# A change to a kernel

A Trainium2 kernel in Tile for eight cores. Each change is traced through the code before it is run; then its result is given, and at the end why.

## The inputs

From the reference program:

~~~python
D_MODEL = 1024
BATCH = 1
SEQ = 1024
DEPTH = 1
CHUNK = 64
MIX_WIDTH = D_MODEL
POOL_WIDTH = MIX_WIDTH // 2
POOL_WINDOWS = (2, 4, 8, 16)
POOL_GROUPS = len(POOL_WINDOWS)
POOL_GROUP_DIM = POOL_WIDTH // POOL_GROUPS
HGRN_WIDTH = MIX_WIDTH - POOL_WIDTH
HGRN_EXPAND = 128
HGRN_HEADS = HGRN_WIDTH // HGRN_EXPAND
HGRN_DK = HGRN_EXPAND
HGRN_DV = HGRN_WIDTH // HGRN_HEADS
IN_COLS = POOL_WIDTH + 4 * HGRN_WIDTH
D_FF = 2816
CONV_WIDTH = 3
LN_EPS = 1e-5
RMS_EPS = 1e-6
ALPHA = (2.0 * DEPTH) ** 0.25
BETA = (8.0 * DEPTH) ** -0.25
kernel_name = "hymba_pool_hgrn2_deepnorm_block"
_first_inputs = setup_float32
_narrow_inputs = setup_float32
~~~

The reference program's inputs, by name, type and shape, before any split over the cores:

~~~text
x: bfloat16 [1, 1024, 1024]
w_in: bfloat16 [1, 1024, 2560]
pool_w: bfloat16 [1, 4, 128, 128]
pool_scale: bfloat16 [1, 512]
hgrn_lb: bfloat16 [2, 512]
hgrn_gnorm: bfloat16 [1, 128]
w_out: bfloat16 [1, 1024, 1024]
ln1_g: bfloat16 [1, 1024]
ln1_b: bfloat16 [1, 1024]
w_up: bfloat16 [1, 1024, 5632]
conv_w: bfloat16 [1, 3, 5632]
conv_b: bfloat16 [1, 5632]
w_down: bfloat16 [1, 2816, 1024]
ln2_g: bfloat16 [1, 1024]
ln2_b: bfloat16 [1, 1024]
~~~

## The kernel

This version passes the check below. Parts that the changes do not touch are left out, as marked.

~~~python
import numpy as np
import ml_dtypes
from concourse import mybir
import concourse.bass as bass
from concourse.kernels.custom_comms.mesh import tile_mesh_allgather_device, tile_mesh_alltoall_device
A = mybir.ActivationFunctionType
O = mybir.AluOpType
BF = mybir.dt.bfloat16
F32 = mybir.dt.float32
U16 = mybir.dt.uint16
ds = bass.ds
G8 = [list(range(8))]
ALPHA = 2.0 ** 0.25
# ... lines 14 to 22 left out
    def span(lo, hi):
        return ((tau > lo) & (tau <= hi)).astype(np.float32)
    r8 = (tt // 8) * 8 + 3
    mats = [np.eye(128, dtype=np.float32), span(r8, tt) - span(tt, r8)]
    masks = [((tau // 8 == tt // 8) & (tau <= tt)).astype(np.float32)]
    for H in (8, 16, 32, 64):
        s0 = (tt // (2 * H)) * 2 * H
        r = s0 + H - 1
        mats.append(np.where(tt > r, span(r, tt), span(tt, r)))
        masks.append(((tau >= s0) & (tau <= r) & (tt > r)).astype(np.float32))
    mats.append((tau <= tt).astype(np.float32))
    mats.append((tau > tt).astype(np.float32))
    return np.concatenate(mats + masks, axis=1).astype(ml_dtypes.bfloat16)
NMAT = 8
def _core_consts():
    out = np.zeros((8, 128, 5 * 128), np.float32)
    t = np.arange(128)
    for c in range(8):
        h, j = c // 2, c % 2
        w = WINDOWS[h]
        tau, tt = t[:, None], t[None, :]
        band = ((tau <= tt) & (tau > tt - w)).astype(np.float32)
        diag = band / w - np.eye(128)
        first = band / np.minimum(tt + 1, w) - np.eye(128)
        cross = ((tau - 128) > tt - w).astype(np.float32) / w
        halo = np.zeros((128, 128), np.float32)
        halo[:16] = cross[112:]
        out[c, :, 0:128] = first if j == 0 else diag
        out[c, :, 128:256] = diag
        out[c, :, 256:384] = cross
        out[c, :, 384:512] = 0.0 if j == 0 else halo
        out[c, :, 512:640] = halo
    return out.astype(ml_dtypes.bfloat16)
def _flags():
    f = np.zeros((8, 128, 2), np.float32)
    for c in range(8):
        f[c, :, 0] = c % 2
    return f
def kernel(tc, ins, outs):
    nc = tc.nc
    V, S, G, T = nc.vector, nc.scalar, nc.gpsimd, nc.tensor
    D = nc.sync
    pid = nc.partition_id()
    h = nc.snap(pid // 2)
    j = nc.snap(pid % 2)
    x, w_in = ins["x"], ins["w_in"]
    gc_d = nc.inline_tensor(_global_consts(), name="gconst")
    cc_d = nc.inline_tensor(_core_consts(), name="cconst")
    fl_d = nc.inline_tensor(_flags(), name="fconst")
    from contextlib import ExitStack
    with ExitStack() as es:
        cp = es.enter_context(tc.sbuf_pool(name="cp", bufs=1))
        wp = es.enter_context(tc.sbuf_pool(name="wp", bufs=2))
        ps = es.enter_context(tc.psum_pool(name="ps", bufs=1))
        xin = [cp.tile([128, 2, 1024], BF, name=f"xin{w}") for w in range(2)]
        xh = [cp.tile([16, 1024], BF, name=f"xh{w}") for w in range(2)]
        gcst = cp.tile([128, (NMAT + NLEV) * 128], BF, name="gcst")
        w_f = cp.tile([128, 8, 128], BF, name="w_f")
        w_qg = cp.tile([128, 8, 256], BF, name="w_qg")
        w_ix = cp.tile([128, 8, 256], BF, name="w_ix")
        lbB = cp.tile([128, 2, 128], BF, name="lbB")
        prm = cp.tile([10, 128], BF, name="prm")
        flg = cp.tile([128, 2], F32, name="flg")
        ccst = cp.tile([128, 5 * 128], BF, name="ccst")
        pw = cp.tile([128, 128], BF, name="pw")
        cw = cp.tile([8, 352], BF, name="cw")
        w_out = cp.tile([128, 8, 512], BF, name="w_outt")
        xres = cp.tile([128, 2, 512], BF, name="xres")
        w_up = cp.tile([128, 2, 8, 352], BF, name="w_upt")
        rowB = cp.tile([128, 4, 512], BF, name="rowB")
        w_dn = cp.tile([128, 8, 3, 512], BF, name="w_dnt")
        wiv = w_in[0].rearrange("(k p) n -> p k n", p=128)
        def load_win(dst, base):
            D.dma_start(out=dst, in_=wiv[:, :, ds(h * 128 + base, 128)])
        def load_x(w):
            for b in range(2):
                D.dma_start(out=xin[w][:, b], in_=x[0, ds(j * 256 + 512 * w + 128 * b, 128), :])
        warm = cp.tile([1, 8], F32, name="warm")
        V.memset(warm[:], 0.0)
        S.preload_act_table_set("natural_log_exp_and_others")
# ... lines 103 to 124 stand in the diff
        def bulk_load(out, in_, lag=2):
            i_ = D.dma_start(out=out, in_=in_)
            if len(bulk) >= lag:
                tc.add_manual_dep(i_.ins, bulk[-lag].ins.name, mybir.DependencyInfo(mybir.DependencyClass.Sync, mybir.DependencyReason.DATA), reason="pace bulk loads")
            bulk.append(i_)
        wov = ins["w_out"][0].rearrange("(k p) n -> p k n", p=128)
        for k in range(0, 8, 2):
            bulk_load(w_out[:, k:k + 2], wov[:, k:k + 2, ds(j * 512, 512)])
        for w in range(2):
            for jj in range(2):
                D.dma_start(out=xres[64 * jj:64 * jj + 64, w, :], in_=x[0, ds(h * 64 + 512 * w + 256 * jj, 64), ds(j * 512, 512)])
        wuv = ins["w_up"][0].rearrange("(k p) n -> p k n", p=128)
        for k in range(0, 8, 2):
            for part in range(2):
                bulk_load(w_up[:, part, k:k + 2], wuv[:, k:k + 2, ds(pid * 352 + 2816 * part, 352)])
        for part in range(2):
            D.dma_start(out=cw[4 * part:4 * part + 3, :], in_=ins["conv_w"][0, :, ds(pid * 352 + 2816 * part, 352)])
            D.dma_start(out=cw[4 * part + 3:4 * part + 4, :], in_=ins["conv_b"][:, ds(pid * 352 + 2816 * part, 352)])
        for k, nm in enumerate(("ln1_g", "ln1_b")):
            bulk_load(rowB[:, k, :], ins[nm][:, ds(j * 512, 512)].to_broadcast([128, 512]))
        wdv = ins["w_down"][0].rearrange("(r f) n -> f r n", f=352)
        def late_loads(after):
            bulk.append(after)
            bulk.append(after)
            for r in range(0, 8, 2):
                for m in range(3):
                    n = 128 if m < 2 else 96
                    bulk_load(w_dn[:n, r:r + 2, m, :], wdv[128 * m:128 * m + n, r:r + 2, ds(j * 512, 512)])
            for k, nm in enumerate(("ln2_g", "ln2_b")):
                bulk_load(rowB[:, 2 + k, :], ins[nm][:, ds(j * 512, 512)].to_broadcast([128, 512]))
        def mat(k, n=1):
            return gcst[:, k * 128:(k + n) * 128]
        ident = mat(0)
        ones_t = cp.tile([128, 128], BF, name="ones_t")
        V.memset(ones_t[:], 1.0)
        ones_m = ones_t[:]
# ... lines 161 to 168 stand in the diff
            pw_ = ps.tile([128, 512], F32, name="pwarm", tag="u", bufs=3)
            for _ in range(n):
                T.matmul(pw_[:].rearrange("p (a b) -> p a b", a=4), lhsT=ones_m, rhs=ones_m.unsqueeze(1).to_broadcast([128, 4, 128]), start=True, stop=True)
        def bc2(ap):
            return ap.unsqueeze(1).to_broadcast([128, 2, 128])
        lr_ = cp.tile([128, 4, 128], F32, name="lrow")
        lbr = cp.tile([128, 2, 128], F32, name="lbr")
# ... lines 176 to 183 stand in the diff
            V.tensor_scalar(out=lw_[:, 0], in0=lr_[:, 0], scalar1=-1.0, scalar2=40.0, op0=O.mult, op1=O.min)
            S.activation(out=lr_[:, 2], in_=lr_[:, 1], func=A.Exp)
            S.activation(out=lw_[:, 1], in_=lw_[:, 0], func=A.Exp)
            S.activation(out=lr_[:, 3], in_=lr_[:, 2], func=A.Ln, bias=1.0)
# ... lines 188 to 197 stand in the diff
            V.tensor_copy(out=prmT[:, lo:hi], in_=pp[:, lo:hi])
        cwT = cp.tile([128, 24], F32, name="cwT")
        def conv_params():
            pp = ps.tile([128, 24], BF, name="ppc", tag="m", bufs=1)
            for m in range(3):
                n = 128 if m < 2 else 96
                T.transpose(pp[0:n, 8 * m:8 * m + 8], cw[:, 128 * m:128 * m + n], ident[0:8, 0:8])
            V.tensor_copy(out=cwT[:, 0:16], in_=pp[:, 0:16])
            V.tensor_copy(out=cwT[0:96, 16:24], in_=pp[0:96, 16:24])
        def cvp(m, part, k):
            n = 128 if m < 2 else 96
            return cwT[0:n, 8 * m + 4 * part + k:8 * m + 4 * part + k + 1]
        st_state = {}
        def stage1(w, res):
            xT = wp.tile([128, 8, 272], BF, name="xT")
            for b in range(2):
                pt = ps.tile([128, 8, 128], BF, name="pt", tag="s1", bufs=4)
                for k in range(8):
                    T.transpose(pt[:, k, :], xin[w][:, b, 128 * k:128 * k + 128], ident)
                V.tensor_copy(out=xT[:, 0:4, 16 + 128 * b:144 + 128 * b], in_=pt[:, 0:4])
# ... lines 218 to 292 stand in the diff
                pes.append(pe)
                if bank < 3:
                    for b in range(2):
                        T.matmul(pe[:, :, b, :], lhsT=lh[:, b], rhs=mat(2 * bank, 2).rearrange("p (l t) -> p l t", l=2), start=True, stop=True)
                else:
                    for b in range(2):
                        T.matmul(pe[:, 0, b, :], lhsT=lh[:, b], rhs=mat(6), start=True, stop=True)
# ... lines 300 to 321 stand in the diff
            V.tensor_tensor(out=x8k[:], in0=kT[:], in1=E[:, 0, 256:512], op=O.mult)
            lev = [(x8k, x8q)]
            for li, H in enumerate((8, 16, 32, 64)):
                X = wp.tile([128, 256], BF, name=f"X{H}", bufs=1)
                Ev = E[:, 1 + li // 2, 256 * (li % 2):256 * (li % 2) + 256].rearrange("p (n s i) -> p n s i", s=2, i=H)
                Xv = X[:].rearrange("p (n s i) -> p n s i", s=2, i=H)
                V.tensor_tensor(out=Xv[:, :, 0], in0=kT[:].rearrange("p (n s i) -> p n s i", s=2, i=H)[:, :, 0], in1=Ev[:, :, 0], op=O.mult)
                V.tensor_tensor(out=Xv[:, :, 1], in0=q2[:].rearrange("p (n s i) -> p n s i", s=2, i=H)[:, :, 1], in1=Ev[:, :, 1], op=O.mult)
                lev.append((X, X))
            qP = wp.tile([128, 256], BF, name="qP", bufs=1)
            V.tensor_tensor(out=qP[:], in0=q2[:], in1=E[:, 3, 0:256], op=O.mult)
            kS = wp.tile([128, 128], BF, name="kS", bufs=1)
# ... lines 334 to 340 stand in the diff
            for l in range(NLEV):
                a_, b_ = lev[l]
                for b in range(2):
                    T.matmul(pls[l // 2][:, l % 2, b], lhsT=a_[:, 128 * b:128 * b + 128], rhs=b_[:, 128 * b:128 * b + 128], start=True, stop=True)
            p2 = pls[2][:, 1, 0]
            T.matmul(p2, lhsT=kS[:], rhs=qP[:, 128:256], start=True, stop=True)
            for l in range(NLEV):
# ... lines 348 to 354 stand in the diff
            for k in range(8):
                T.matmul(pg[:], lhsT=w_qg[:, k, 128:256], rhs=xT[:, k, 16:272], start=k == 0, stop=k == 7)
            gc_ = wp.tile([128, 256], F32, name="gc_", bufs=1)
            V.tensor_scalar(out=gc_[:], in0=pg[:], scalar1=-40.0, scalar2=None, op0=O.max)
            S.activation(out=gc_[:], in_=gc_[:], func=A.Exp, scale=-1.0)
            S.activation(out=gc_[:], in_=gc_[:], func=A.Ln, bias=1.0)
# ... lines 361 to 371 stand in the diff
                    T.matmul(pxp[:, b], lhsT=xT[:, k, 16 + 128 * b:144 + 128 * b], rhs=w_ix[:, k, 128:256], start=k == 0, stop=k == 7)
            pxh = ps.tile([16, 128], F32, name="pxh", tag="s1", bufs=4)
            for k in range(8):
                T.matmul(pxh[:], lhsT=xT[:, k, 0:16], rhs=w_ix[:, k, 128:256], start=k == 0, stop=k == 7)
            xp = wp.tile([128, 2, 128], BF, name="xp", bufs=1)
# ... lines 377 to 383 stand in the diff
            T.matmul(pd[:, 1], lhsT=xp[:, 1], rhs=ccst[:, 128:256], start=True, stop=False)
# ... lines 385 to 398 stand in the diff
            sin = wp.tile([128, 128], BF, name="sin")
            dd = wp.tile([128, 1], F32, name="dd")
            if w == 0:
                V.tensor_scalar(out=sin[:], in0=s0, scalar1=flg[:, 0:1], scalar2=None, op0=O.mult)
            else:
                ss = st_state["S"]
                V.scalar_tensor_tensor(out=dd[:], in0=sv2[:, 0, 128:129], scalar=-1.0, in1=sv2[:, 0, 129:130], op0=O.add, op1=O.add)
# ... lines 406 to 411 stand in the diff
            T.matmul(po[:, 128:256], lhsT=v[:, 1], rhs=P[:, 1], start=True, stop=False)
            T.matmul(po[:, 128:256], lhsT=v[:, 0], rhs=P2[:], start=False, stop=False)
# ... lines 414 to 428 stand in the diff
            res["y", w] = yrv
            if w == 0:
                V.tensor_tensor(out=dd[:], in0=sv2[:, 1, 128:129], in1=sv2[:, 1, 129:130], op=O.add)
# ... lines 432 to 441 stand in the diff
            tile_mesh_allgather_device(tc, sr[:], sv[:], "R p f -> S p R f", replica_groups=G8, stream="n")
            yield
            pr = wp.tile([128, 2, 2], F32, name=f"pr{nm}")
            V.tensor_copy(out=pr[:], in_=sr[:, ds(2 * h, 2), :])
            q = wp.tile([128, 8], F32, name=f"nq{nm}")
            V.tensor_tensor(out=q[:, 0:2], in0=pr[:, 0], in1=pr[:, 1], op=O.add)
            V.tensor_tensor(out=q[:, 2:3], in0=pr[:, 0, 0:1], in1=pr[:, 1, 0:1], op=O.subtract)
            V.tensor_tensor(out=q[:, 3:4], in0=q[:, 2:3], in1=q[:, 2:3], op=O.mult)
            V.scalar_tensor_tensor(out=q[:, 4:5], in0=q[:, 3:4], scalar=0.5, in1=q[:, 1:2], op0=O.mult, op1=O.add)
            V.tensor_scalar(out=q[:, 5:6], in0=q[:, 0:1], scalar1=0.5, scalar2=None, op0=O.mult)
            S.activation(out=q[:, 6:7], in_=q[:, 4:5], func=A.Ln, scale=0.5, bias=eps[:, 1:2])
            S.activation(out=q[:, 7:8], in_=q[:, 6:7], func=A.Exp, scale=-0.5)
            zn = wp.tile([128, 512], BF, name=f"zn{nm}")
            V.tensor_scalar(out=zn[:], in0=z[:], scalar1=q[:, 5:6], scalar2=q[:, 7:8], op0=O.subtract, op1=O.mult)
# ... lines 456 to 469 stand in the diff
            for k in range(4):
                T.transpose(pz[:, k], zn[:, 128 * k:128 * k + 128], ident)
            for k in range(4):
                if k % 2 == 0:
                    V.tensor_scalar(out=hs[:, k], in0=pz[:, k], scalar1=prmT[:, 2 + k:3 + k], scalar2=prmT[:, 6 + k:7 + k], op0=O.mult, op1=O.add)
                else:
                    S.activation(out=hs[:, k], in_=pz[:, k], func=A.Identity, scale=prmT[:, 2 + k:3 + k], bias=prmT[:, 6 + k:7 + k])
            hT = wp.tile([128, 8, 4, 128], BF, name="hT", tag="big8")
            tile_mesh_allgather_device(tc, hT[:].rearrange("p r k t -> p r (k t)"), hs[:].rearrange("p k t -> p (k t)"), "R p f -> S p R f", replica_groups=G8, stream="h")
            hr = wp.tile([128, 512], BF, name="hr", bufs=1)
            G.tensor_tensor(out=hr[:], in0=zn[:], in1=rowB[:, 0], op=O.mult)
            hr2 = wp.tile([128, 512], F32, name="hr2")
            G.tensor_tensor(out=hr2[:], in0=hr[:], in1=rowB[:, 1], op=O.add)
            res["h", w] = hT
            res["r", w] = hr2
            yield
        tails = {}
# ... lines 487 to 496 stand in the diff
                    pu = ps.tile([128, 512], F32, name="pu", tag="u", bufs=3)
                    for kt in range(8):
                        c_, k = kt // 4, kt % 4
# ... lines 500 to 505 stand in the diff
                    else:
                        G.tensor_copy(out=u[:n, 0:2], in_=tails[m, part][:n, :])
                    S.copy(out=u[:n, 2:514], in_=pu[:n, :])
                    if w == 0:
                        tl = cp.tile([128, 2], BF, name=f"tl{m}{part}")
                        G.tensor_copy(out=tl[:n, :], in_=u[:n, 512:514])
                        tails[m, part] = tl
# ... lines 513 to 552 stand in the diff
            ob = wp.tile([128, 512], BF, name="ob")
            V.tensor_tensor(out=ob[:], in0=o1[:], in1=rowB[:, 3], op=O.add)
            oall = wp.tile([128, 8, 512], BF, name="oall", tag="big8")
            tile_mesh_allgather_device(tc, oall[:], ob[:], "R p f -> S p R f", replica_groups=G8, stream="o")
            for jj in range(2):
                dst = outs[0][0, 512 * w + 256 * jj:512 * w + 256 * jj + 256, :].rearrange("(b i) (c n) -> i b c n", b=4, c=2)
                D.dma_start(out=dst, in_=oall[64 * jj:64 * jj + 64].rearrange("p (b c) n -> p b c n", c=2))
            yield
        res = {}
        gens = {}
        stages = {1: stage1, 2: stage2, 3: stage3, 4: stage4}
        def adv(st, w, n=1):
            if (st, w) not in gens:
                gens[st, w] = stages[st](w, res)
            if isinstance(n, str):
                while next(gens[st, w]) != n:
                    pass
            else:
                for _ in range(n):
# ... lines 572 to 603 stand in the diff
~~~

## The check

Each version is built for the chip and then run in the instruction-level simulator with its race detector on. The run must end, and the outputs must be finite and agree with the reference within bounds. A version can fail by a data race, a semaphore race, a deadlock, NaN or inf, wrong values, a read of memory that it has not written, or a refusal by the build. The simulator fills memory that was never written with NaN and refuses most reads of bytes that still belong to an earlier tile. Tile gives a tile its slot at its first write; tiles of one tag take their slots in the order in which the code first writes them, while other ready work may be reordered; a deadlock over slots is found when the kernel is built.

## Change 1, to the kernel above

~~~diff
--- before.py
+++ after.py
@@ -103,22 +103,22 @@
         S.activation(out=warm[:, 0:2], in_=warm[:, 2:4], func=A.Exp)
         D.dma_start(out=gcst[:, 0:128], in_=gc_d[:, 0:128])
         load_x(0)
+        D.dma_start(out=xh[0][:], in_=x[0, ds(j * 240, 16), :])
         S.dma_start(out=lbB[:], in_=ins["hgrn_lb"][:, ds(h * 128, 128)].unsqueeze(0).to_broadcast([128, 2, 128]))
         load_win(w_f[:], 1024)
         load_win(w_ix[:, :, 0:128], 1536)
         load_win(w_qg[:, :, 0:128], 512)
         D.dma_start(out=gcst[:, 128:1024], in_=gc_d[:, 128:1024])
+        load_x(1)
+        D.dma_start(out=xh[1][:], in_=x[0, ds(j * 256 + 496, 16), :])
         load_win(w_qg[:, :, 128:256], 2048)
         D.dma_start(out=gcst[:, 1024:], in_=gc_d[:, 1024:])
         load_win(w_ix[:, :, 128:256], 0)
-        D.dma_start(out=xh[0][:], in_=x[0, ds(j * 240, 16), :])
         D.dma_start(out=prm[0:1, :], in_=ins["hgrn_gnorm"][:, :])
         D.dma_start(out=prm[1:2, :], in_=ins["pool_scale"][:, ds(h * 128, 128)])
         D.dma_start(out=flg[:], in_=fl_d[ds(pid, 1), :, :].rearrange("o p f -> (o p) f"))
         D.dma_start(out=ccst[:], in_=cc_d[ds(pid, 1), :, :].rearrange("o p f -> (o p) f"))
         D.dma_start(out=pw[:], in_=ins["pool_w"][0, ds(h, 1), :, :].rearrange("o p f -> (o p) f"))
-        load_x(1)
-        D.dma_start(out=xh[1][:], in_=x[0, ds(j * 256 + 496, 16), :])
         D.dma_start(out=prm[2:6, :], in_=ins["ln1_g"][0, ds(j * 512, 512)].rearrange("(k p) -> k p", p=128))
         D.dma_start(out=prm[6:10, :], in_=ins["ln1_b"][0, ds(j * 512, 512)].rearrange("(k p) -> k p", p=128))
         bulk = []
@@ -161,8 +161,6 @@
         def mask(l):
             return gcst[:, (NMAT + l) * 128:(NMAT + l + 1) * 128].bitcast(U16).unsqueeze(1).to_broadcast([128, 2, 128])
         eps = cp.tile([128, 3], F32, name="eps")
-        one_f = cp.tile([1, 1], F32, name="one_f")
-        V.memset(one_f[:], 1.0)
         V.memset(eps[:, 0:1], 1e-6)
         V.memset(eps[:, 1:2], 1e-5)
         def dense(n):
@@ -176,8 +174,6 @@
         lw_ = cp.tile([128, 3, 128], F32, name="lw_")
         lbRow, omlRow = lbr[:, 0], lbr[:, 1]
         prmT = cp.tile([128, 12], F32, name="prmT")
-        lq = cp.tile([128, 1], F32, name="lq")
-        l1mlb = lq[:, 0:1]
         def lb_rows():
             V.tensor_tensor(out=lr_[:, 0], in0=lbB[:, 1], in1=lbB[:, 0], op=O.subtract)
             V.tensor_scalar(out=lr_[:, 1], in0=lr_[:, 0], scalar1=40.0, scalar2=None, op0=O.min)
@@ -188,10 +184,6 @@
             S.activation(out=lw_[:, 2], in_=lw_[:, 1], func=A.Ln, bias=1.0)
             S.activation(out=lbr[:, 0], in_=lr_[:, 3], func=A.Exp, scale=-1.0)
             S.activation(out=lbr[:, 1], in_=lw_[:, 2], func=A.Exp, scale=-1.0)
-        def lb_col():
-            pc = ps.tile([128, 1], F32, name="pc", tag="m", bufs=1)
-            T.matmul(pc[:], lhsT=lw_[0:1, 2, :], rhs=one_f[0:1, :], start=True, stop=True)
-            V.tensor_scalar(out=lq[:], in0=pc[:], scalar1=-1.0, scalar2=None, op0=O.mult)
         def params(lo, hi):
             pp = ps.tile([128, 16], BF, name="pp", tag="m", bufs=1)
             T.transpose(pp[:, 0:hi], prm[0:hi, :], ident[0:hi, 0:hi])
@@ -218,75 +210,56 @@
                 S.copy(out=xT[:, 4:8, 16 + 128 * b:144 + 128 * b], in_=pt[:, 4:8])
                 if w == 0 and b == 0:
                     lb_rows()
+            pth = ps.tile([128, 8, 16], BF, name="pth", tag="s1", bufs=4)
+            for k in range(8):
+                T.transpose(pth[:, k, :], xh[w][:, 128 * k:128 * k + 128], ident[0:16, 0:16])
+            V.tensor_copy(out=xT[:, :, 0:16], in_=pth[:])
             yield "xT"
             pf = ps.tile([128, 2, 128], F32, name="pf", tag="s1", bufs=4)
             for b in range(2):
                 for k in range(8):
                     T.matmul(pf[:, b], lhsT=xT[:, k, 16 + 128 * b:144 + 128 * b], rhs=w_f[:, k], start=k == 0, stop=k == 7)
-            pfT = ps.tile([128, 256], F32, name="pfT", tag="s1", bufs=4)
+            pi = ps.tile([128, 2, 128], F32, name="pi", tag="s1", bufs=4)
+            for b in range(2):
+                for k in range(8):
+                    T.matmul(pi[:, b], lhsT=xT[:, k, 16 + 128 * b:144 + 128 * b], rhs=w_ix[:, k, 0:128], start=k == 0, stop=k == 7)
+            pq = ps.tile([128, 256], F32, name="pq", tag="s1", bufs=4)
             for k in range(8):
-                T.matmul(pfT[:], lhsT=w_f[:, k], rhs=xT[:, k, 16:272], start=k == 0, stop=k == 7)
+                T.matmul(pq[:], lhsT=w_qg[:, k, 0:128], rhs=xT[:, k, 16:272], start=k == 0, stop=k == 7)
             fc = wp.tile([128, 2, 128], F32, name="fc", bufs=1)
             V.tensor_scalar(out=fc[:], in0=pf[:], scalar1=-40.0, scalar2=None, op0=O.max)
             e1 = wp.tile([128, 2, 128], F32, name="e1", bufs=1)
             S.activation(out=e1[:], in_=fc[:], func=A.Exp, scale=-1.0)
             L1 = wp.tile([128, 2, 128], F32, name="L1", bufs=1)
             S.activation(out=L1[:], in_=e1[:], func=A.Ln, bias=1.0)
-            fcT = wp.tile([128, 256], F32, name="fcT", bufs=1)
-            V.tensor_scalar(out=fcT[:], in0=pfT[:], scalar1=-40.0, scalar2=None, op0=O.max)
             le = wp.tile([128, 2, 128], F32, name="le", bufs=1)
             V.tensor_tensor(out=le[:], in0=e1[:], in1=bc2(lbRow), op=O.mult)
-            eT = wp.tile([128, 256], F32, name="eT", bufs=1)
-            S.activation(out=eT[:], in_=fcT[:], func=A.Exp, scale=-1.0)
             L2 = le
             S.activation(out=L2[:], in_=le[:], func=A.Ln, bias=1.0)
-            LT = eT
-            S.activation(out=LT[:], in_=eT[:], func=A.Ln, bias=1.0)
             sn = wp.tile([128, 2, 128], F32, name="sn", bufs=1)
-            G.tensor_tensor(out=sn[:], in0=fc[:], in1=L1[:], op=O.add)
+            V.tensor_tensor(out=sn[:], in0=fc[:], in1=L1[:], op=O.add)
+            kx = sn
+            S.activation(out=kx[:], in_=sn[:], func=A.Exp, scale=-1.0)
             lh = wp.tile([128, 2, 128], BF, name="lh", bufs=1)
             V.tensor_tensor(out=lh[:], in0=L2[:], in1=L1[:], op=O.subtract)
+            kn = wp.tile([128, 2, 128], BF, name="kn", bufs=1)
+            V.tensor_tensor(out=kn[:], in0=kx[:], in1=bc2(omlRow), op=O.mult)
+            v = wp.tile([128, 2, 128], BF, name="v", bufs=2)
+            S.copy(out=v[:], in_=pi[:])
             yield "f"
-            pi = ps.tile([128, 256], F32, name="pi", tag="u", bufs=3)
-            for b in range(2):
-                for k in range(8):
-                    T.matmul(pi[:, 128 * b:128 * b + 128], lhsT=xT[:, k, 16 + 128 * b:144 + 128 * b], rhs=w_ix[:, k, 0:128], start=k == 0, stop=k == 7)
-            if w == 0:
-                lb_col()
-            pq = ps.tile([128, 256], F32, name="pq", tag="u", bufs=3)
-            for k in range(8):
-                T.matmul(pq[:], lhsT=w_qg[:, k, 0:128], rhs=xT[:, k, 16:272], start=k == 0, stop=k == 7)
-            v = wp.tile([128, 2, 128], BF, name="v", bufs=1)
-            S.copy(out=v[:].rearrange("p b t -> p (b t)"), in_=pi[:])
-            sT = wp.tile([128, 256], F32, name="sT", bufs=1)
-            V.tensor_tensor(out=sT[:], in0=fcT[:], in1=LT[:], op=O.add)
-            kT = wp.tile([128, 256], BF, name="kT", bufs=1)
-            S.activation(out=kT[:], in_=sT[:], func=A.Exp, scale=-1.0, bias=l1mlb)
-            yield "i"
-            pn = ps.tile([128, 258], F32, name="pn", tag="s1", bufs=4)
-            pn2 = pn[:, 0:256].rearrange("p (b t) -> p b t", b=2)
+            pn = ps.tile([128, 258], F32, name="pn", tag="u", bufs=3)
             T.matmul(pn[:, 0:128], lhsT=mat(7), rhs=lh[:, 0], start=True, stop=False)
             T.matmul(pn[:, 0:128], lhsT=ones_m, rhs=lh[:, 1], start=False, stop=True)
             T.matmul(pn[:, 128:256], lhsT=mat(7), rhs=lh[:, 1], start=True, stop=True)
             T.matmul(pn[:, 256:257], lhsT=lh[:, 0], rhs=ones_t[:, 0:1], start=True, stop=False)
             T.matmul(pn[:, 256:257], lhsT=lh[:, 1], rhs=ones_t[:, 0:1], start=False, stop=True)
             E = wp.tile([128, 4, 512], BF, name="E", bufs=1)
-            pe0 = ps.tile([128, 2, 128], F32, name="pe0", tag="s1", bufs=4)
+            pe0 = ps.tile([128, 2, 128], F32, name="pe0", tag="u", bufs=3)
             for b in range(2):
                 T.matmul(pe0[:, b, :], lhsT=lh[:, b], rhs=mat(1), start=True, stop=True)
-            dn = wp.tile([128, 2, 128], F32, name="dn", bufs=1)
-            V.tensor_tensor(out=dn[:], in0=pn2, in1=sn[:], op=O.subtract)
-            en = dn
-            S.activation(out=en[:], in_=dn[:], func=A.Exp)
-            snd = wp.tile([128, 130], BF, name="snd")
-            dt_ = wp.tile([128, 1], F32, name="dt_")
-            S.activation(out=dt_[:], in_=pn[:, 256:257], func=A.Exp)
-            qc = wp.tile([128, 256], F32, name="qc", bufs=1)
-            V.tensor_scalar(out=qc[:], in0=pq[:], scalar1=-40.0, scalar2=None, op0=O.max)
-            kh = wp.tile([128, 2, 128], BF, name="kh", bufs=1)
-            V.tensor_tensor(out=kh[:], in0=en[:], in1=bc2(omlRow), op=O.mult)
-            S.activation(out=E[:, 0, 0:256], in_=pe0[:].rearrange("p b t -> p (b t)"), func=A.Exp)
-            S.activation(out=E[:, 0, 256:512], in_=pe0[:].rearrange("p b t -> p (b t)"), func=A.Exp, scale=-1.0)
+            pkT = ps.tile([128, 2, 128], BF, name="pkT", tag="m", bufs=1)
+            for b in range(2):
+                T.transpose(pkT[:, b], kn[:, b], ident)
             pes = []
             for bank in range(1, 4):
                 pe = ps.tile([128, 2, 2, 128], F32, name="pe", tag="s1", bufs=4)
@@ -300,22 +273,35 @@
                     T.matmul(pe[:, 1, 0, :], lhsT=lh[:, 0], rhs=mat(7), start=True, stop=True)
                     T.matmul(pe[:, 1, 1, :], lhsT=lh[:, 1], rhs=mat(6), start=True, stop=False)
                     T.matmul(pe[:, 1, 1, :], lhsT=lh[:, 0], rhs=ones_m, start=False, stop=True)
+            en = wp.tile([128, 256], F32, name="en", bufs=1)
+            S.activation(out=en[:], in_=pn[:, 0:256], func=A.Exp)
+            dt_ = wp.tile([128, 1], F32, name="dt_")
+            S.activation(out=dt_[:], in_=pn[:, 256:257], func=A.Exp)
+            qc = wp.tile([128, 256], F32, name="qc", bufs=1)
+            V.tensor_scalar(out=qc[:], in0=pq[:], scalar1=-40.0, scalar2=None, op0=O.max)
+            kh = wp.tile([128, 2, 128], BF, name="kh", bufs=1)
+            V.tensor_tensor(out=kh[:], in0=en[:].rearrange("p (b t) -> p b t", b=2), in1=kn[:], op=O.mult)
+            S.activation(out=E[:, 0, 0:256], in_=pe0[:].rearrange("p b t -> p (b t)"), func=A.Exp)
+            S.activation(out=E[:, 0, 256:512], in_=pe0[:].rearrange("p b t -> p (b t)"), func=A.Exp, scale=-1.0)
+            S.activation(out=qc[:], in_=qc[:], func=A.Exp, scale=-1.0)
+            S.activation(out=qc[:], in_=qc[:], func=A.Ln, bias=1.0)
+            S.activation(out=qc[:], in_=qc[:], func=A.Exp, scale=-1.0)
+            kT = wp.tile([128, 256], BF, name="kT", bufs=1)
+            V.tensor_copy(out=kT[:], in_=pkT[:].rearrange("p b t -> p (b t)"))
+            snd = wp.tile([128, 130], BF, name="snd")
             V.tensor_copy(out=snd[:, 128:129], in_=dt_[:])
             V.tensor_tensor(out=snd[:, 129:130], in0=dt_[:], in1=snd[:, 128:129], op=O.subtract)
-            pS = ps.tile([128, 128], F32, name="pS", tag="s1", bufs=4)
+            yield "s1"
+            pS = ps.tile([128, 128], F32, name="pS", tag="u", bufs=3)
             for b in range(2):
                 T.matmul(pS[:], lhsT=kh[:, b], rhs=v[:, b], start=b == 0, stop=b == 1)
             V.tensor_copy(out=snd[:, 0:128], in_=pS[:])
             srv = wp.tile([128, 8, 130], BF, name="srv")
             tile_mesh_allgather_device(tc, srv[:], snd[:], "R p f -> S p R f", replica_groups=G8, stream="st")
-            S.activation(out=qc[:], in_=qc[:], func=A.Exp, scale=-1.0)
-            S.activation(out=qc[:], in_=qc[:], func=A.Ln, bias=1.0)
-            S.activation(out=qc[:], in_=qc[:], func=A.Exp, scale=-1.0)
             q2 = wp.tile([128, 256], BF, name="q2", bufs=1)
             V.tensor_tensor(out=q2[:], in0=pq[:], in1=qc[:], op=O.mult)
             for bank in range(1, 4):
                 S.activation(out=E[:, bank], in_=pes[bank - 1][:].rearrange("p l b t -> p (l b t)"), func=A.Exp)
-            yield "st"
             x8q = wp.tile([128, 256], BF, name="x8q", bufs=1)
             V.tensor_tensor(out=x8q[:], in0=q2[:], in1=E[:, 0, 0:256], op=O.mult)
             x8k = wp.tile([128, 256], BF, name="x8k", bufs=1)
@@ -334,7 +320,7 @@
             V.tensor_tensor(out=kS[:], in0=kT[:, 0:128], in1=E[:, 3, 256:384], op=O.mult)
             qt = wp.tile([128, 128], BF, name="qt", bufs=1)
             V.tensor_tensor(out=qt[:], in0=q2[:, 128:256], in1=E[:, 3, 384:512], op=O.mult)
-            yield "X"
+            yield "s2"
             P = wp.tile([128, 2, 128], BF, name="P")
             G.memset(P[:], 0.0)
             pls = [ps.tile([128, 2, 2, 128], F32, name="pl", tag="s1", bufs=4) for _ in range(3)]
@@ -348,7 +334,7 @@
                 V.copy_predicated(out=P[:], mask=mask(l), data=pls[l // 2][:, l % 2])
             P2 = wp.tile([128, 128], BF, name="P2", bufs=1)
             S.copy(out=P2[:], in_=p2)
-            yield "sc"
+            yield "s3"
             if w == 0:
                 params(0, 2)
             pg = ps.tile([128, 256], F32, name="pg", tag="s1", bufs=4)
@@ -361,11 +347,6 @@
             S.activation(out=gc_[:], in_=gc_[:], func=A.Exp, scale=-1.0)
             gate = wp.tile([128, 256], BF, name="gate")
             V.scalar_tensor_tensor(out=gate[:], in0=pg[:], scalar=prmT[:, 0:1], in1=gc_[:], op0=O.mult, op1=O.mult)
-            yield "g"
-            pth = ps.tile([128, 8, 16], BF, name="pth", tag="s1", bufs=4)
-            for k in range(8):
-                T.transpose(pth[:, k, :], xh[w][:, 128 * k:128 * k + 128], ident[0:16, 0:16])
-            V.tensor_copy(out=xT[:, :, 0:16], in_=pth[:])
             pxp = ps.tile([128, 2, 128], F32, name="pxp", tag="s1", bufs=4)
             for b in range(2):
                 for k in range(8):
@@ -377,7 +358,7 @@
             S.copy(out=xp[:], in_=pxp[:])
             xph = wp.tile([16, 128], BF, name="xph")
             S.copy(out=xph[:], in_=pxh[:])
-            yield "xp"
+            yield "s4"
             pd = ps.tile([128, 2, 128], F32, name="pd", tag="s1", bufs=4)
             T.matmul(pd[:, 0], lhsT=xp[:, 0], rhs=ccst[:, 0:128] if w == 0 else ccst[:, 128:256], start=True, stop=False)
             T.matmul(pd[:, 0], lhsT=xph[:], rhs=ccst[0:16, 384:512] if w == 0 else ccst[0:16, 512:640], start=False, stop=True)
@@ -385,14 +366,13 @@
             T.matmul(pd[:, 1], lhsT=xp[:, 0], rhs=ccst[:, 256:384], start=False, stop=True)
             dT = wp.tile([128, 2, 128], BF, name="dT", bufs=1)
             S.copy(out=dT[:], in_=pd[:])
-            yield "pd"
+            yield "s6"
             py = ps.tile([128, 256], F32, name="py", tag="s1", bufs=4)
             T.matmul(py[:], lhsT=pw[:], rhs=dT[:].rearrange("p b t -> p (b t)"), start=True, stop=True)
             ysend = wp.tile([128, 8, 2, 64], BF, name="ysend")
             def dup(ap):
                 return ap.rearrange("p (b i) -> p b i", b=4).unsqueeze(2).to_broadcast([128, 4, 2, 64])
             S.activation(out=ysend[:, :, 0, :].rearrange("p (b c) i -> p b c i", c=2), in_=dup(py[:]), func=A.Copy, scale=prmT[:, 1:2])
-            yield "py"
             sv2 = wp.tile([128, 2, 130], BF, name="sv2")
             V.tensor_copy(out=sv2[:], in_=srv[:, ds(2 * h, 2), :])
             s0, s1 = sv2[:, 0, 0:128], sv2[:, 1, 0:128]
@@ -406,6 +386,7 @@
                 t1 = wp.tile([128, 128], F32, name="t1s", bufs=1)
                 V.scalar_tensor_tensor(out=t1[:], in0=ss[:], scalar=dd[:], in1=s0, op0=O.mult, op1=O.add)
                 V.scalar_tensor_tensor(out=sin[:], in0=t1[:], scalar=flg[:, 0:1], in1=ss[:], op0=O.mult, op1=O.add)
+            yield "s7"
             po = ps.tile([128, 256], F32, name="po", tag="s1", bufs=4)
             T.matmul(po[:, 0:128], lhsT=v[:, 0], rhs=P[:, 0], start=True, stop=False)
             T.matmul(po[:, 0:128], lhsT=sin[:], rhs=qP[:, 0:128], start=False, stop=True)
@@ -414,15 +395,15 @@
             T.matmul(po[:, 128:256], lhsT=sin[:], rhs=qt[:], start=False, stop=True)
             o2 = wp.tile([128, 256], BF, name="o2", bufs=1)
             S.activation(out=o2[:], in_=po[:], func=A.Square)
-            pm = ps.tile([128, 256], F32, name="pm", tag="s1", bufs=4)
+            t2 = wp.tile([128, 256], BF, name="t2", bufs=1)
+            V.tensor_tensor(out=t2[:], in0=po[:], in1=gate[:], op=O.mult)
+            yield "s8"
+            pm = ps.tile([128, 256], F32, name="pm", tag="m", bufs=1)
             T.matmul(pm[:], lhsT=ones_m, rhs=o2[:], start=True, stop=True)
-            yield "po"
             lr = wp.tile([128, 256], F32, name="lr", bufs=1)
             S.activation(out=lr[:], in_=pm[:], func=A.Ln, scale=1.0 / 128, bias=eps[:, 0:1])
             rs = wp.tile([128, 256], F32, name="rs", bufs=1)
             S.activation(out=rs[:], in_=lr[:], func=A.Exp, scale=-0.5)
-            t2 = wp.tile([128, 256], BF, name="t2", bufs=1)
-            V.tensor_tensor(out=t2[:], in0=po[:], in1=gate[:], op=O.mult)
             V.tensor_tensor(out=ysend[:, :, 1, :].rearrange("p (b c) i -> p b c i", c=2), in0=dup(t2[:]), in1=dup(rs[:]), op=O.mult)
             yrv = wp.tile([128, 2, 8, 64], BF, name="yrv")
             tile_mesh_alltoall_device(tc, yrv[:], ysend[:], "R p S a i -> S p a R i", replica_groups=G8, stream="y")
@@ -432,10 +413,17 @@
                 ss = wp.tile([128, 128], F32, name="ss")
                 V.scalar_tensor_tensor(out=ss[:], in0=s0, scalar=dd[:], in1=s1, op0=O.mult, op1=O.add)
                 st_state["S"] = ss
-            yield "y"
-        def norm(z, nm, res):
-            bs = wp.tile([128, 6], F32, name=f"bs{nm}")
-            V.bn_stats(out=bs[:], in_=z[:])
+            yield "s9"
+        def halves(w, nm, res, lhs, rhs, resid, z, tags):
+            bs = wp.tile([128, 2, 6], F32, name=f"bs{nm}")
+            for c_ in range(2):
+                pz_ = ps.tile([128, 256], F32, name=f"pz{nm}", tag=tags[c_], bufs={"m": 1, "s1": 4, "u": 3}[tags[c_]])
+                for i_, (l_, r_) in enumerate(zip(lhs, rhs)):
+                    T.matmul(pz_[:], lhsT=l_, rhs=r_[:, 256 * c_:256 * c_ + 256], start=i_ == 0, stop=i_ == len(lhs) - 1)
+                V.scalar_tensor_tensor(out=z[:, 256 * c_:256 * c_ + 256], in0=resid[:, 256 * c_:256 * c_ + 256], scalar=ALPHA, in1=pz_[:], op0=O.mult, op1=O.add)
+                V.bn_stats(out=bs[:, c_], in_=z[:, 256 * c_:256 * c_ + 256])
+            return bs
+        def norm(z, bs, nm, res):
             sv = wp.tile([128, 2], F32, name=f"sv{nm}")
             V.bn_aggr(out=sv[:], in_=bs[:])
             sr = wp.tile([128, 8, 2], F32, name=f"sr{nm}")
@@ -456,14 +444,10 @@
             res[0] = zn
         def stage2(w, res):
             yrv = res["y", w]
-            px = ps.tile([128, 512], F32, name="px", tag="m", bufs=1)
-            for a in range(2):
-                for hh in range(4):
-                    T.matmul(px[:], lhsT=yrv[:, a, 2 * hh:2 * hh + 2, :].rearrange("p r i -> p (r i)"), rhs=w_out[:, 4 * a + hh, :], start=a + hh == 0, stop=a * 4 + hh == 7)
             z = wp.tile([128, 512], F32, name="z", bufs=1)
-            V.scalar_tensor_tensor(out=z[:], in0=xres[:, w, :], scalar=ALPHA, in1=px[:], op0=O.mult, op1=O.add)
+            bs = halves(w, "1", res, [yrv[:, a, 2 * hh:2 * hh + 2, :].rearrange("p r i -> p (r i)") for a in range(2) for hh in range(4)], [w_out[:, i, :] for i in range(8)], xres[:, w, :], z, ("m", "s1"))
             r_ = {}
-            yield from norm(z, "1", r_)
+            yield from norm(z, bs, "1", r_)
             zn = r_[0]
             hs = wp.tile([128, 4, 128], BF, name="hs")
             pz = ps.tile([128, 4, 128], BF, name="pz", tag="m", bufs=1)
@@ -487,10 +471,7 @@
         mark = []
         def stage3(w, res):
             hT = res["h", w]
-            asend = wp.tile([128, 8, 3, 128], BF, name="asend", bufs=1)
-            if True:
-                G.memset(asend[96:128, :, 2, :], 0.0)
-            accs = {}
+            accs = res["acc", w] = {}
             for m in range(3):
                 n = 128 if m < 2 else 96
                 for part in range(2):
@@ -500,6 +481,7 @@
                         rhs = hT[:, :, k, :].rearrange("p (b c) (j i) -> p c j b i", c=2, j=2)[:, c_]
                         mm = T.matmul(pu[:n, :], lhsT=w_up[:, part, kt, 128 * m:128 * m + n], rhs=rhs, start=kt == 0, stop=kt == 7)
                     mark.append(mm)
+                    yield "mm"
                     u = wp.tile([128, 514], BF, name="u", bufs=3)
                     if w == 0:
                         G.memset(u[:n, 0:2], 0.0)
@@ -513,40 +495,38 @@
                     m2 = wp.tile([128, 512], BF, name="m2")
                     S.activation(out=m2[:n, :], in_=pu[:n, :], func=A.Identity, scale=cvp(m, part, 2), bias=cvp(m, part, 3))
                     m0 = wp.tile([128, 512], BF, name="m0")
-                    (G if part == 1 else V).tensor_scalar(out=m0[:n, :], in0=u[:n, 0:512], scalar1=cvp(m, part, 0), scalar2=None, op0=O.mult)
+                    V.tensor_scalar(out=m0[:n, :], in0=u[:n, 0:512], scalar1=cvp(m, part, 0), scalar2=None, op0=O.mult)
                     m1 = wp.tile([128, 512], BF, name="m1")
                     V.tensor_scalar(out=m1[:n, :], in0=u[:n, 1:513], scalar1=cvp(m, part, 1), scalar2=None, op0=O.mult)
                     s_ = wp.tile([128, 512], BF, name="s_")
-                    V.tensor_tensor(out=s_[:n, :], in0=m2[:n, :], in1=m1[:n, :], op=O.add)
+                    V.tensor_tensor(out=s_[:n, :], in0=m0[:n, :], in1=m1[:n, :], op=O.add)
                     ac = wp.tile([128, 512], BF, name=f"ac{part}", bufs=3)
-                    V.tensor_tensor(out=ac[:n, :], in0=s_[:n, :], in1=m0[:n, :], op=O.add)
+                    V.tensor_tensor(out=ac[:n, :], in0=s_[:n, :], in1=m2[:n, :], op=O.add)
                     accs[m, part] = ac
-                    yield
-            for m in range(3):
-                n = 128 if m < 2 else 96
-                ga = wp.tile([128, 512], BF, name="ga")
-                S.activation(out=ga[:n, :], in_=accs[m, 0][:n, :], func=A.Gelu_apprx_tanh)
-                for jj in range(2):
-                    o_ = asend[:n, :, m, 64 * jj:64 * jj + 64].rearrange("p (b c) i -> p b c i", c=2)
-                    def dp(t_):
-                        return t_[:n, 256 * jj:256 * jj + 256].rearrange("p (b i) -> p b i", b=4).unsqueeze(2).to_broadcast([n, 4, 2, 64])
-                    V.tensor_tensor(out=o_, in0=dp(ga), in1=dp(accs[m, 1]), op=O.mult)
-                yield
-            arv = wp.tile([128, 8, 3, 128], BF, name="arv")
-            tile_mesh_alltoall_device(tc, arv[:].rearrange("p r m t -> p r (m t)"), asend[:].rearrange("p r m t -> p r (m t)"), replica_groups=G8, stream="a")
-            res["a", w] = arv
-            yield
+                    yield "ev"
+        def gate_(w, m):
+            accs = res["acc", w]
+            n = 128 if m < 2 else 96
+            ga = wp.tile([128, 512], BF, name="ga")
+            S.activation(out=ga[:n, :], in_=accs[m, 0][:n, :], func=A.Gelu_apprx_tanh)
+            asend = wp.tile([128, 8, 128], BF, name=f"asend{m}", bufs=1)
+            if m == 2:
+                G.memset(asend[96:128], 0.0)
+            for jj in range(2):
+                o_ = asend[:n, :, 64 * jj:64 * jj + 64].rearrange("p (b c) i -> p b c i", c=2)
+                def dp(t_):
+                    return t_[:n, 256 * jj:256 * jj + 256].rearrange("p (b i) -> p b i", b=4).unsqueeze(2).to_broadcast([n, 4, 2, 64])
+                V.tensor_tensor(out=o_, in0=dp(ga), in1=dp(accs[m, 1]), op=O.mult)
+            arv = wp.tile([128, 8, 128], BF, name=f"arv{m}")
+            tile_mesh_alltoall_device(tc, arv[:], asend[:], replica_groups=G8, stream=f"a{m}")
+            res["a", w, m] = arv
         def stage4(w, res):
-            arv, hr2 = res["a", w], res["r", w]
-            pz2 = ps.tile([128, 512], F32, name="pz2", tag="m", bufs=1)
-            for R in range(8):
-                for m in range(3):
-                    n = 128 if m < 2 else 96
-                    T.matmul(pz2[:], lhsT=arv[:n, R, m, :], rhs=w_dn[:n, R, m, :], start=R + m == 0, stop=R == 7 and m == 2)
+            hr2 = res["r", w]
             z2 = wp.tile([128, 512], F32, name="z2", bufs=1)
-            V.scalar_tensor_tensor(out=z2[:], in0=hr2[:], scalar=ALPHA, in1=pz2[:], op0=O.mult, op1=O.add)
+            sel = [(m, R, 128 if m < 2 else 96) for m in range(3) for R in range(8)]
+            bs = halves(w, "2", res, [res["a", w, m][:n, R, :] for m, R, n in sel], [w_dn[:n, R, m, :] for m, R, n in sel], hr2, z2, ("m", "u"))
             r_ = {}
-            yield from norm(z2, "2", r_)
+            yield from norm(z2, bs, "2", r_)
             zn2 = r_[0]
             o1 = wp.tile([128, 512], BF, name="o1", bufs=1)
             V.tensor_tensor(out=o1[:], in0=zn2[:], in1=rowB[:, 2], op=O.mult)
@@ -572,32 +552,43 @@
                     next(gens[st, w], None)
         E_ = mybir.EngineType
         with tc.manual_schedule(engines={E_.PE, E_.Activation, E_.DVE}):
+            def U(w, n, what):
+                for _ in range(n):
+                    adv(3, w, what)
             dense(10)
-            adv(1, 0, "sc")
+            adv(1, 0, "s2")
             adv(1, 1, "xT")
-            adv(1, 0, "y")
-            adv(1, 1, "i")
+            adv(1, 0, "s4")
+            adv(1, 1, "f")
+            adv(1, 0, "s8")
+            adv(1, 1, "s1")
+            adv(1, 0, "s9")
+            adv(1, 1, "s3")
             adv(2, 0, 1)
-            adv(1, 1, "st")
             params(2, 10)
+            adv(1, 1, "s6")
             adv(2, 0, 9)
-            adv(1, 1, "sc")
+            adv(1, 1, "s9")
             conv_params()
-            adv(3, 0, 1)
+            dense(8)
+            adv(3, 0, "mm")
             late_loads(mark[0])
-            adv(1, 1, "py")
-            adv(3, 0, 1)
-            adv(1, 1, "po")
-            adv(3, 0, 1)
-            adv(1, 1, "y")
-            adv(3, 0, 1)
+            adv(3, 0, "mm")
             adv(2, 1, 1)
-            adv(3, 0, 1)
+            adv(3, 0, "mm")
+            adv(3, 0, "ev")
             adv(2, 1, 9)
-            adv(3, 0, 9)
-            adv(3, 1, 9)
-            adv(4, 0, 1)
-            adv(3, 1, 9)
+            adv(3, 0, "mm")
+            gate_(0, 0)
+            adv(3, 0, "mm")
+            adv(3, 0, "mm")
+            gate_(0, 1)
+            adv(3, 0, "ev")
+            gate_(0, 2)
+            for m in range(3):
+                adv(3, 1, "ev")
+                adv(3, 1, "ev")
+                gate_(1, m)
             S.preload_act_table_set("natural_log_exp_and_others")
             adv(4, 0, 9)
             adv(4, 1, 9)
~~~

### Trace

**Step 1. Hunks in order.**
- Loads: `xh[0]`, `load_x(1)`, `xh[1]` are issued earlier; same bytes and slices.
- `one_f`, `lq`, `l1mlb`, `lb_col` are removed.
- stage1 front: `pth` moves before `yield "xT"`; `pfT`, `fcT`, `eT`, `sT` go; `pi`, `pq` move to tag `s1`; new `kn`; `v` gets `bufs=2`; `pn`, `pe0` use `u`; new `pkT` in `m`.
- stage1 middle: `en`, `kh`, `kT`, `snd` are reordered; `pS` uses `u`; yields are renamed.
- stage1 end: `pm` uses `m`; `t2` moves up.
- `halves` splits the projections into two 256-column banks; `bs` becomes [128,2,6].
- stage3 yields "mm"/"ev"; `gate_` has three `asend{m}`, `arv{m}` and streams `a0`..`a2`.
- stage4 loops m outside R. The driver order changes.

**Step 2. Removed names.** Is any still read? `lb_col` was the only user of `one_f` and `lq`; `kT` was the only user of `l1mlb`. Both uses leave with them. `lw_[:, 2]` still feeds `lbr[:, 1]`. No printed line keeps a dangling name.

**Step 3. The new key path.** `sn = fc + L1` is f + ln(1+e^-f) = ln(1+e^f). `kx` is exp(-sn) = sigmoid(-f). `kn` multiplies by `omlRow`, which is `exp(-lw_[:,2])`, the same factor that `l1mlb` supplied as a logarithm. The old `kT` was exp(-sT + l1mlb), so `kn` transposed is equal up to bf16 rounding. The old `kh` was exp(pn - sn)·oml; the new one is exp(pn)·kn, the same product. `pn` sums log decays, so exp stays finite. `kx = sn` runs in place on one tile, and `sn` has no later reader.

**Step 4. Legality of `pkT`.** `kn` is BF, `ident` BF, `pkT` BF: the Trainium skill's PSUM page states that a transpose writes the input dtype uncast and that 2-byte elements go in pairs. Runs of 128 elements begin at bytes 0 and 256, so each pair is an aligned word. The same page says a transpose clears the bank's bits; nothing accumulates in this tile, so the second transpose keeps the first one's data. `V.tensor_copy(out=kT[:], in_=pkT...)` reads one PSUM input. Legal.

**Step 5. Accumulation groups.** Does a second `start=True` break an open group? `pf`, `pi`: b=0 runs k=0..7 to stop before b=1 begins. `pn`: columns 0:128 close, then 128:256, then 256:257. `pe` of bank 3 closes each group before the next. `halves` gives each half its own tile, hence its own bank. No group is open when another starts.

**Step 6. PSUM slots under the fixed order.** Tags are s1=4, u=3, m=1, eight banks in all. Could a tile wait on a reader placed later?
- w=0 to "s2": `pt`, `pt`, `pth`, `pf` take four; `pi` takes the first `pt`'s slot after its copies. `pf` ends at `fc`, `pi` at `v`, both before "f". Then `pq` plus three `pe` fill four. `pq` ends at `q2` and the `pe` at the E activations, before "s2". `pls` follows.
- w=1 "xT": three tiles, read at once. w=0 to "s4": three `pls`, then `pg`, `pxp`, `pxh`, all read inside.
- w=1 "f" leaves only `pq(1)`. w=0 to "s8": `pd`, `py`, `po` one at a time; `t2` now reads `po` before "s8".
- w=1 "s1": `pq(1)` and three `pe(1)` hold all of s1. Next is w=0 "s9", whose only PSUM tile is `pm`, tag `m`; `pkT(1)` was already copied to `kT`. So it does not need a fifth s1 slot.
- w=1 "s3": `pS` in u, where `pn(1)` and `pe0(1)` were read before "s1".
- `adv(2,0,1)`: halves in `m` (after `pm` was read by `lr`) and s1 (after `pls`). `params(2, 10)` takes `m` after the `z` line.

Every reader precedes the next claimant in program order, so no slot cycle appears.

**Step 7. Single-buffer SBUF tiles with interleaved stages.** `v(1)` is written at w=1 "f", before `po(0)` reads `v(0)`; `bufs=2` covers that. `lh(1)`, `kn(1)` come after w=0's `pe`, `pkT` and `kh`. `E(1)`, `kT(1)` are written in w=1 "s1"; their w=0 readers ended by "s2". `qP`, `qt` are read at `po(0)` in "s8", and rewritten in w=1's "s2" segment, later. `P2(1)` comes after `po(0)`. `t2` and `o2` of w=1 follow w=0's "s9". `st_state["S"]` is set before w=0 "s9" is yielded and read in w=1's "s7" segment, after it.

**Step 8. Halo and sends.** `xT[:, :, 0:16]` is written before `pxh` reads it; w=0 and w=1 have their own `xh`, each with its load. `snd` is complete before the gather: 128 and 129 from `dt_`, 0:128 from `pS`.

**Step 9. `halves`.** For c_=0, `r_[:, 0:256]`; c_=1, `r_[:, 256:512]`. Stage2 pairs index i = 4a+hh with `w_out[:, i, :]`, the old pairing; start at i=0, stop at 7. Stage4 has 24 pairs, both lists from `sel`, start at 0 and stop at 23, n=96 for m=2 on both operands. `z` takes one PSUM input. `bn_aggr` combines two equal groups of 256, which gives the mean and variance of 512. `z` with `bufs=1` is read by `zn` in `adv(2,0,9)` before `adv(2,1,1)` writes it.

**Step 10. Stage3 driver.** w=0 calls run mm1; ev1,mm2; ev2,mm3; ev3; mm4; gate 0; ev4,mm5; ev5,mm6; gate 1; ev6; gate 2. Gate 0 needs units 1 and 2 (done), gate 1 units 3 and 4 (ev4 done), gate 2 units 5 and 6 (done). `mark[0]` exists before `late_loads`. Live `pu` never exceeds three. w=1: mm1,ev1; mm2,ev2; gate 0; and so on. `ac0` and `ac1` have three slots each; w=1's first reuses w=0 m=0, whose readers in gate 0 came earlier. `tails` are written in w=0's evictions. No generator is asked past its last yield by a string.

**Step 11. `gate_` and the exchange.** For m=2, rows 96:128 of `asend2` are memset and 0:96 written, so the send reads no unwritten byte. Shapes [128,8,128] match the old `p r (m t)` form with a third of the width. `asend0(1)` waits on its w=0 exchange by the tile dependency. The `arv{m}` tiles have two slots each, total unchanged. `res` is bound before `gate_` is called. The internals of the exchange library for three new streams are not printed.

**Step 12. Space.** `arv` and `asend` keep their totals; `fcT`, `eT`, `sT` (1 KiB each) go, `kn` and a second `v` add 512 bytes each. The sum falls.

**Step 13. Weighing.** No fault followed from a step. The riskiest new access is the `m` bank, shared by `pkT(1)` and `pm(0)` while s1 is full; it is closed by `V.tensor_copy(out=kT[:], in_=pkT[:]...)` standing before `yield "s1"`. What remains is the unprinted handling of the three streams. The forecast is that the check will be met.

Verdict before the run: it passes the check (chance of passing: 86 in 100).

### Result

The version passed the check.

## Why change 1 passed

A near version deadlocked:

~~~text
concourse.bass_interp.DeadlockException: Deadlock detected!
Tile u_1080 (needed by I-1081, InstMemset from kernel.py::487) is waiting for a slot of tag 'u' (without tag= or offset=, a tile's tag is its name) of pool 'wp' (bufs=3); all of that tag's slots are held by u_1010, u_929, u_986.
Tile asend2_1328 (needed by I-1329, InstMemset from kernel.py::514) is waiting for a slot of tag 'asend2' (without tag= or offset=, a tile's tag is its name) of pool 'wp' (bufs=1); all of that tag's slots are held by asend2_1158.
[cut]
~~~

From that version to this one:

~~~diff
--- before.py
+++ after.py
@@ -245,5 +245,5 @@
             kn = wp.tile([128, 2, 128], BF, name="kn", bufs=1)
             V.tensor_tensor(out=kn[:], in0=kx[:], in1=bc2(omlRow), op=O.mult)
-            v = wp.tile([128, 2, 128], BF, name="v", bufs=1)
+            v = wp.tile([128, 2, 128], BF, name="v", bufs=2)
             S.copy(out=v[:], in_=pi[:])
             yield "f"
@@ -399,5 +399,5 @@
             V.tensor_tensor(out=t2[:], in0=po[:], in1=gate[:], op=O.mult)
             yield "s8"
-            pm = ps.tile([128, 256], F32, name="pm", tag="s1", bufs=4)
+            pm = ps.tile([128, 256], F32, name="pm", tag="m", bufs=1)
             T.matmul(pm[:], lhsT=ones_m, rhs=o2[:], start=True, stop=True)
             lr = wp.tile([128, 256], F32, name="lr", bufs=1)
~~~

The change interleaves stage 1 of the two windows more finely, so the fixed engine orders can close a slot cycle. The place most easily broken is `adv(1, 1, "f")` before `adv(1, 0, "s8")`. With `bufs=1`, `S.copy(out=v[:], in_=pi[:])` of window 1 needs window 0's `po` matmuls to have read `v`. On ACT the copy to `dT` stands behind it, `py` needs `dT`, and on PE `po` follows `py`. `bufs=2` breaks that ring.

The second place is `pm`. After `adv(1, 1, "s1")` window 1's `pq` and three `pe` hold all four `s1` slots. Their last readers, `q2` on DVE and the activations of `E[:, bank]` on ACT, stand behind window 0's `ysend` product and `lr`, which need `pm`. Tag `m` is free, because `kT` copied `pkT` before `yield "s1"`.

The near version had both old lines, and each closes a ring by itself in the code; separately, not run. Its cut message names only `u_1080` and `asend2_1328`, likely Pool memsets stalled downstream.

The earlier kernel also had `v` with `bufs=1` and `pm` in `s1`. There `adv(1, 0, "y")` ended window 0's stage 1 before window 1 passed "xT". The rule, slots taken at first write in code order, comes from the stated check.

On a chip. No chip run of this version is shown, and a pass in the simulator leaves that open.

The trace in hindsight. The forecast was right. Step 6 decided it by counting `pq(1)` and three `pe(1)` in `s1` at window 0's "s9" and placing `pm` in `m`. Step 7 found that `v(1)` is written before `po(0)` reads `v(0)` and closed it with `bufs=2`, without spelling out the ring through `dT` and `py`. One clause of Step 7 is loose: only `E[:, 0]` of `E(1)` is written before w=1's "s1", and banks 1 to 3 follow that yield, still after window 0's readers. Step 11 left the unprinted exchange internals for three streams open; the pass settles that for the simulator only.

To carry over. When two iterations are interleaved under a fixed engine order, check for every single-buffer tile and full PSUM tag whether the last reader of the old tile stands, on any engine queue, behind work that needs the new one or that is queued behind its first write.
